# Trunk kernel: rework of the start-up phase, side-job order, early pair order, modulation sums, norm scratch, gate storage and pool sizes

A Trainium2 kernel in Tile, reviewed for correctness before it was run.

## The reference

~~~python
import math
import jax
import jax.numpy as jnp
from jax import lax
import numpy as np
D_MODEL = 1024
BATCH = 1
SEQ = 2048
DEPTH = 1
N_MIXERS = 3
EPS = 1e-6
CONV_WIDTH = 3
E_CONV = 2 * D_MODEL
HEAD_DIM = 64
ATT_HEADS = D_MODEL // HEAD_DIM
E_ATT = ATT_HEADS * HEAD_DIM
DILATION_PATTERNS = ((128, 1), (512, 4), (2048, 16))
N_DIL_GROUPS = len(DILATION_PATTERNS)
ATT_BLOCK = 128
REL_BUCKETS = 32
REL_MAX_DIST = 2048
NEG_INF = -1e30
E_SSM = D_MODEL
SSM_GROUP = 16
SSM_GROUPS = E_SSM // SSM_GROUP
SSM_STATE = 64
DT_MIN = 0.001
DT_MAX = 0.1
kernel_name = 'hybrid_conv_dilattn_s5_adaln_trunk'
def rmsnorm(x, g=None):
    xf = x.astype(jnp.float32)
    y = xf * lax.rsqrt(jnp.mean(xf * xf, axis=-1, keepdims=True) + EPS)
    if g is not None:
        y = y * g.astype(jnp.float32)
    return y.astype(x.dtype)
def ada_modulation(c, w, b):
    mod = jax.nn.silu(c) @ w + b
    shift, scale, gate = jnp.split(mod, 3, axis=-1)
    return shift[:, None, :], scale[:, None, :], gate[:, None, :]
def short_conv_mixer(h, w_in, conv_w, conv_b, w_out):
    u, gc, gb, z = jnp.split(h @ w_in, 4, axis=-1)
    v = gc * u
    conv = lax.conv_general_dilated(
        v, conv_w[:, None, :], window_strides=(1,), padding=[(CONV_WIDTH - 1, 0)],
        dimension_numbers=('NWC', 'WIO', 'NWC'), feature_group_count=v.shape[-1])
    y = gb * (conv + conv_b) * jax.nn.silu(z)
    return y @ w_out
def t5_bucket(dist):
    max_exact = REL_BUCKETS // 2
    d = np.maximum(dist, 0)
    ratio = np.log(np.maximum(d, 1) / max_exact) / math.log(REL_MAX_DIST / max_exact)
    large = np.minimum(max_exact + (ratio * (REL_BUCKETS - max_exact)).astype(np.int64), REL_BUCKETS - 1)
    return np.where(d < max_exact, d, large).astype(np.int32)
def dilated_window_attention(q, k, v, bias_h, window, dil):
    B, S, H, Dh = q.shape
    L = S // dil
    wsub = window // dil
    assert wsub <= ATT_BLOCK
    nb = -(-L // ATT_BLOCK)
    Lp = nb * ATT_BLOCK
    def to_sub(a):
        a = a.reshape(B, L, dil, H, Dh).transpose(0, 2, 1, 3, 4)
        a = jnp.pad(a, ((0, 0), (0, 0), (0, Lp - L), (0, 0), (0, 0)))
        return a.reshape(B, dil, nb, ATT_BLOCK, H, Dh)
    def with_prev(a):
        prev = jnp.pad(a[:, :, :-1], ((0, 0), (0, 0), (1, 0), (0, 0), (0, 0), (0, 0)))
        return jnp.concatenate([prev, a], axis=3)
    qb = to_sub(q)
    kw = with_prev(to_sub(k))
    vw = with_prev(to_sub(v))
    s = jnp.einsum('brnqhd,brnkhd->brnhqk', qb, kw).astype(jnp.float32) / math.sqrt(Dh)
    qi = np.arange(ATT_BLOCK)[:, None]
    ki = np.arange(2 * ATT_BLOCK)[None, :]
    dist = ATT_BLOCK + qi - ki
    in_band = (dist >= 0) & (dist <= wsub)
    first = in_band & (ki >= ATT_BLOCK)
    valid = np.concatenate([first[None], np.broadcast_to(in_band, (nb - 1,) + in_band.shape)], axis=0)
    bucket = t5_bucket(dist * dil)
    bias = jnp.transpose(bias_h[bucket], (2, 0, 1)).astype(jnp.float32)
    s = jnp.where(valid[None, None, :, None], s + bias, NEG_INF)
    m = jnp.max(s, axis=-1, keepdims=True)
    p = jnp.exp(s - m)
    den = jnp.sum(p, axis=-1)
    o = jnp.einsum('brnhqk,brnkhd->brnqhd', p.astype(vw.dtype), vw)
    o = o / jnp.swapaxes(den, -1, -2)[..., None]
    lse = jnp.swapaxes(m[..., 0] + jnp.log(den), -1, -2)
    o = o.reshape(B, dil, Lp, H, Dh)[:, :, :L].transpose(0, 2, 1, 3, 4).reshape(B, S, H, Dh)
    lse = lse.reshape(B, dil, Lp, H)[:, :, :L].transpose(0, 2, 1, 3).reshape(B, S, H)
    return o, lse
def dilated_attention_mixer(h, w_in, w_out, rel_bias):
    B, S, _ = h.shape
    proj = h @ w_in
    n_qkv = 3 * N_DIL_GROUPS * E_ATT
    qkv = proj[..., :n_qkv].reshape(B, S, N_DIL_GROUPS, 3, ATT_HEADS, HEAD_DIM)
    z = proj[..., n_qkv:]
    outs = []
    lses = []
    for g, (window, dil) in enumerate(DILATION_PATTERNS):
        o, lse = dilated_window_attention(
            qkv[:, :, g, 0], qkv[:, :, g, 1], qkv[:, :, g, 2],
            rel_bias[:, g * ATT_HEADS:(g + 1) * ATT_HEADS], window, dil)
        outs.append(o)
        lses.append(lse)
    wgt = jax.nn.softmax(jnp.stack(lses, axis=0), axis=0)
    o = jnp.einsum('gbsh,gbshd->bshd', wgt, jnp.stack(outs, axis=0).astype(jnp.float32))
    y = o.reshape(B, S, E_ATT).astype(h.dtype) * jax.nn.silu(z)
    return y @ w_out
def s5_mixer(h, w_in, log_dt, lambda_re, lambda_im, b_re, b_im, c_re, c_im, d_skip, w_glu, b_glu, w_out):
    B, S, _ = h.shape
    u, z = jnp.split(h @ w_in, 2, axis=-1)
    uf = u.astype(jnp.float32)
    ug = uf.reshape(B, S, SSM_GROUPS, SSM_GROUP)
    dt = jnp.exp(log_dt.astype(jnp.float32))[:, None]
    lr = lambda_re.astype(jnp.float32)
    li = lambda_im.astype(jnp.float32)
    mag = jnp.exp(lr * dt)
    ar = mag * jnp.cos(li * dt)
    ai = mag * jnp.sin(li * dt)
    inv = 1.0 / (lr * lr + li * li)
    qr = ((ar - 1.0) * lr + ai * li) * inv
    qi = (ai * lr - (ar - 1.0) * li) * inv
    br = b_re.astype(jnp.float32)
    bi = b_im.astype(jnp.float32)
    bbr = qr[..., None] * br - qi[..., None] * bi
    bbi = qr[..., None] * bi + qi[..., None] * br
    xr = jnp.einsum('bsgk,gpk->bsgp', ug, bbr)
    xi = jnp.einsum('bsgk,gpk->bsgp', ug, bbi)
    a_r = jnp.broadcast_to(ar[None, None], (1, S, SSM_GROUPS, SSM_STATE))
    a_i = jnp.broadcast_to(ai[None, None], (1, S, SSM_GROUPS, SSM_STATE))
    def combine(e1, e2):
        a1r, a1i, b1r, b1i = e1
        a2r, a2i, b2r, b2i = e2
        return (a2r * a1r - a2i * a1i, a2r * a1i + a2i * a1r,
                a2r * b1r - a2i * b1i + b2r, a2r * b1i + a2i * b1r + b2i)
    _, _, sr, si = lax.associative_scan(combine, (a_r, a_i, xr, xi), axis=1)
    y = (jnp.einsum('bsgp,gkp->bsgk', sr, c_re.astype(jnp.float32))
         - jnp.einsum('bsgp,gkp->bsgk', si, c_im.astype(jnp.float32)))
    y = y.reshape(B, S, E_SSM) + d_skip.astype(jnp.float32) * uf
    g = jax.nn.gelu(y)
    y = g * jax.nn.sigmoid(g @ w_glu.astype(jnp.float32) + b_glu.astype(jnp.float32))
    y = y.astype(h.dtype) * jax.nn.silu(z)
    return y @ w_out
def setup_inputs(seed: int = 0) -> dict:
    key = jax.random.key(seed)
    ks = iter(jax.random.split(key, 64))
    def nrm(shape, scale):
        return jax.random.normal(next(ks), shape, jnp.float32) * scale
    D = D_MODEL
    inp = {}
    inp['x'] = nrm((BATCH, SEQ, D), 1.0)
    inp['c'] = nrm((BATCH, D), 1.0)
    inp['rel_bias'] = nrm((REL_BUCKETS, N_DIL_GROUPS * ATT_HEADS), 0.1)
    inp['final_g'] = 1.0 + nrm((D,), 0.01)
    def ada(prefix):
        inp[prefix + 'ada_w'] = nrm((D, 3 * D), 0.5 * D ** -0.5)
        inp[prefix + 'ada_b'] = nrm((3 * D,), 0.01)
    def conv_layer(prefix):
        ada(prefix)
        inp[prefix + 'w_in'] = nrm((D, 4 * E_CONV), D ** -0.5)
        inp[prefix + 'conv_w'] = nrm((CONV_WIDTH, E_CONV), CONV_WIDTH ** -0.5)
        inp[prefix + 'conv_b'] = nrm((E_CONV,), 0.01)
        inp[prefix + 'w_out'] = nrm((E_CONV, D), E_CONV ** -0.5)
    conv_layer('l0_')
    ada('l1_')
    inp['l1_w_in'] = nrm((D, (3 * N_DIL_GROUPS + 1) * E_ATT), D ** -0.5)
    inp['l1_w_out'] = nrm((E_ATT, D), E_ATT ** -0.5)
    ada('l2_')
    inp['l2_w_in'] = nrm((D, 2 * E_SSM), D ** -0.5)
    inp['l2_log_dt'] = jax.random.uniform(next(ks), (SSM_GROUPS,), jnp.float32, math.log(DT_MIN), math.log(DT_MAX))
    inp['l2_lambda_re'] = -0.5 + nrm((SSM_GROUPS, SSM_STATE), 0.01)
    inp['l2_lambda_im'] = math.pi * jnp.arange(SSM_STATE, dtype=jnp.float32)[None, :] + nrm((SSM_GROUPS, SSM_STATE), 0.01)
    inp['l2_b_re'] = nrm((SSM_GROUPS, SSM_STATE, SSM_GROUP), (2 * SSM_GROUP) ** -0.5)
    inp['l2_b_im'] = nrm((SSM_GROUPS, SSM_STATE, SSM_GROUP), (2 * SSM_GROUP) ** -0.5)
    inp['l2_c_re'] = nrm((SSM_GROUPS, SSM_GROUP, SSM_STATE), SSM_STATE ** -0.5)
    inp['l2_c_im'] = nrm((SSM_GROUPS, SSM_GROUP, SSM_STATE), SSM_STATE ** -0.5)
    inp['l2_d_skip'] = nrm((E_SSM,), 1.0)
    inp['l2_w_glu'] = nrm((E_SSM, E_SSM), E_SSM ** -0.5)
    inp['l2_b_glu'] = nrm((E_SSM,), 0.01)
    inp['l2_w_out'] = nrm((E_SSM, D), E_SSM ** -0.5)
    conv_layer('l3_')
    return inp
def reference(x, c, rel_bias, final_g,
              l0_ada_w, l0_ada_b, l0_w_in, l0_conv_w, l0_conv_b, l0_w_out,
              l1_ada_w, l1_ada_b, l1_w_in, l1_w_out,
              l2_ada_w, l2_ada_b, l2_w_in, l2_log_dt, l2_lambda_re, l2_lambda_im,
              l2_b_re, l2_b_im, l2_c_re, l2_c_im, l2_d_skip, l2_w_glu, l2_b_glu, l2_w_out,
              l3_ada_w, l3_ada_b, l3_w_in, l3_conv_w, l3_conv_b, l3_w_out):
    mixers = (short_conv_mixer, dilated_attention_mixer, s5_mixer)
    layers = (
        (l0_ada_w, l0_ada_b, (l0_w_in, l0_conv_w, l0_conv_b, l0_w_out)),
        (l1_ada_w, l1_ada_b, (l1_w_in, l1_w_out, rel_bias)),
        (l2_ada_w, l2_ada_b, (l2_w_in, l2_log_dt, l2_lambda_re, l2_lambda_im, l2_b_re, l2_b_im,
                              l2_c_re, l2_c_im, l2_d_skip, l2_w_glu, l2_b_glu, l2_w_out)),
        (l3_ada_w, l3_ada_b, (l3_w_in, l3_conv_w, l3_conv_b, l3_w_out)),
    )
    for i in range(DEPTH):
        ada_w, ada_b, mix_params = layers[i]
        shift, scale, gate = ada_modulation(c, ada_w, ada_b)
        h = rmsnorm(x) * (1.0 + scale) + shift
        x = x + gate * mixers[i % N_MIXERS](h, *mix_params)
    return rmsnorm(x, final_g)
_drawn_inputs = setup_inputs
def setup_inputs(seed=0):
    import zlib
    import numpy as np
    out = dict(_drawn_inputs(seed))
    spreads = {}
    factors = {'final_g': 35.599, 'l0_ada_b': 5.339, 'l0_conv_b': 26.422}
    for name, (base, spread) in spreads.items():
        noise = np.random.default_rng([zlib.crc32(name.encode()), seed]).standard_normal(out[name].shape)
        drawn = base * np.exp(spread * noise) if base else spread * noise
        out[name] = jnp.asarray(drawn.astype(out[name].dtype))
    for name, factor in factors.items():
        out[name] = (out[name] * factor).astype(out[name].dtype)
    return out
~~~

## The kernel before

This version passed the check below.

~~~python
from contextlib import ExitStack
import concourse.bass as bass
import concourse.tile as tile
from concourse import mybir
from concourse.masks import make_identity
from concourse._compat import with_exitstack
F32 = mybir.dt.float32
F32R = mybir.dt.float32r
AF = mybir.ActivationFunctionType
ALU = mybir.AluOpType
P = 128
EPS = 1e-6
@with_exitstack
def trunk_kernel(ctx: ExitStack, tc: tile.TileContext, x, c, final_g, ada_w, ada_b,
                 w_in, conv_w, conv_b, w_out, out):
    nc = tc.nc
    S, D = x.shape
    E = w_out.shape[0]
    CW = conv_w.shape[0]
    KD = D // P
    KH = KD // 2
    NJ = E // P
    CH = 512
    NH = 2
    SH = S // NH
    ST = CH // P
    NG = 2 * NJ
    U, GC, GB, Z = range(4)
    const = ctx.enter_context(tc.tile_pool(name="const", bufs=1))
    opp = ctx.enter_context(tc.tile_pool(name="opp", bufs=32))
    wp = ctx.enter_context(tc.tile_pool(name="wp", bufs=6))
    rawp = ctx.enter_context(tc.tile_pool(name="rawp", bufs=4))
    sp = ctx.enter_context(tc.tile_pool(name="sp", bufs=4))
    elp = ctx.enter_context(tc.tile_pool(name="elp", bufs=11))
    small = ctx.enter_context(tc.tile_pool(name="small", bufs=4))
    psum = ctx.enter_context(tc.tile_pool(name="psum", bufs=8, space=bass.MemoryType.PSUM))
    dram = ctx.enter_context(tc.tile_pool(name="dram", bufs=1, space=bass.MemoryType.DRAM))
    def bank():
        return psum.tile([P, 512], F32, name="ps", tag="ps")
    def raw(name="raw"):
        return rawp.tile([P, D], F32, name=name, tag="raw")
    def el(name):
        return elp.tile([P, CH + CW - 1], F32, name=name, tag="el")
    def op(name, dt=F32R):
        return opp.tile([P, 2, CH], dt, name=name, tag="op")
    c_sb = const.tile([P, KD], F32, name="c_sb")
    nc.sync.dma_start(c_sb, c.rearrange("b (p r) -> (b p) r", p=P))
    sc = const.tile([P, KD], F32, name="sc")
    nc.scalar.activation(sc, c_sb, AF.Silu)
    ident = const.tile([P, P], F32, name="ident")
    make_identity(nc, ident)
    ones = const.tile([P, P], F32, name="ones")
    nc.vector.memset(ones, 1.0)
    ones_r = const.tile([P, P], F32R, name="ones_r")
    nc.vector.tensor_copy(ones_r, ones)
    nhalf = const.tile([P, 1], F32, name="nhalf")
    nc.vector.memset(nhalf, -0.5)
    tails = const.tile([P, NJ, CW - 1], F32, name="tails")
    nc.vector.memset(tails, 0.0)
    scale1 = const.tile([P, KD], F32, name="scale1")
    shift = const.tile([P, KD], F32, name="shift")
    gate = const.tile([P, D], F32, name="gate")
    cpar = const.tile([P, NJ, CW + 1], F32, name="cpar")
    y_d = dram.tile([NJ, P, S], F32, name="y_d")
    h_d = dram.tile([2, KD, P, CH], F32, name="h_d")
    op_d = dram.tile([7, KH, P, 2, CH], F32, name="op_d")
    def warm_up(ps, a, n):
        for _ in range(n):
            nc.tensor.matmul(ps[:, :a.shape[1]], lhsT=a[:, :P], rhs=a, start=True, stop=True)
    def square_sum(ss, src, h):
        nc.scalar.activation(el("sq")[:, :512], src, AF.Square, scale=float(D) ** -0.5,
                             accum_out=ss[:, h:h + 1])
    def rstd(ss):
        ms = small.tile([P, 1], F32, name="ms", tag="ms")
        nc.gpsimd.tensor_scalar(ms, ss[:, 0:1], ss[:, 1:2], EPS, ALU.add, ALU.add)
        rs = small.tile([P, 1], F32, name="rs", tag="rs")
        nc.gpsimd.tensor_tensor(rs, ms, nhalf, ALU.pow)
        return rs
    def sums():
        return small.tile([P, 2], F32, name="ss", tag="ss")
    def load_x(ci):
        xs = []
        for t in range(ci * ST, (ci + 1) * ST):
            a = op("xn", F32)
            nc.sync.dma_start(a.rearrange("p h n -> p (h n)"), x[t * P:(t + 1) * P, :])
            xs.append(a)
        return xs
    def norm_x(a):
        ss = sums()
        for h in range(2):
            square_sum(ss, a[:, h], h)
        nc.vector.tensor_scalar_mul(a, a, rstd(ss))
    def turn_x(xns, k):
        tp = bank()
        for t, a in enumerate(xns):
            nc.tensor.transpose(tp[:, t * P:(t + 1) * P], a[:, k // KH, k % KH * P:(k % KH + 1) * P], ident)
        return tp
    def make_h(a, tp, k):
        nc.scalar.activation(a, tp, AF.Identity, bias=shift[:, k:k + 1], scale=scale1[:, k:k + 1])
    def split(src, hi, lo, eng):
        nc.scalar.copy(hi, src)
        eng.tensor_sub(lo, src, hi.bitcast(F32))
    def split_op(src, eng=nc.vector):
        t = op("b")
        split(src, t[:, 0], t[:, 1], eng)
        return t
    ada_v = ada_w.rearrange("(p r) (t n) -> p r t n", p=P, t=3)
    MC = 2 * P
    AR = 2
    def mod_start(k):
        m = sp.tile([P, 2, MC], F32, name="mod", tag="sp")
        nc.vector.memset(m, 0.0)
        nc.sync.dma_start(m[0:1], ada_b.rearrange("(o t n) -> o t n", o=1, t=3)[:, 0:2, k * P:k * P + MC])
        return m
    def load_ada(k):
        tiles = []
        for r in range(0, KD, AR):
            a = op("ada", F32).rearrange("p r (t n) -> p r t n", t=2)
            for t in range(2):
                nc.sync.dma_start(a[:, :, t, :], ada_v[:, r:r + AR, t, k * P:k * P + MC])
            tiles.append(a)
        return tiles
    def mod_sum(m, tiles):
        for i, a in enumerate(tiles):
            for r in range(AR):
                nc.vector.scalar_tensor_tensor(m, a[:, r], sc[:, i * AR + r:i * AR + r + 1], m, ALU.mult, ALU.add)
    def mod_turn(m, k):
        ps = bank()
        for t in range(2):
            nc.tensor.matmul(ps[:, t:t + 1], lhsT=m[:, t, k % 2 * P:(k % 2 + 1) * P], rhs=ones[:, 0:1],
                             start=True, stop=True)
        nc.scalar.copy(shift[:, k:k + 1], ps[:, 0:1])
        nc.scalar.add(scale1[:, k:k + 1], ps[:, 1:2], 1.0)
    def make_gate():
        m = op("gate_m", F32).rearrange("p h n -> p (h n)")
        nc.vector.memset(m, 0.0)
        nc.sync.dma_start(m[0:1], ada_b.rearrange("(o t n) -> o t n", o=1, t=3)[:, 2, :])
        for r in range(KD):
            a = op("ada_g", F32).rearrange("p h n -> p (h n)")
            nc.sync.dma_start(a, ada_v[:, r, 2, :])
            nc.vector.scalar_tensor_tensor(m, a, sc[:, r:r + 1], m, ALU.mult, ALU.add)
            yield
        parts = [op("m_part").rearrange("p h n -> p (h n)") for _ in range(2)]
        split(m, *parts, nc.vector)
        yield
        for h in range(2):
            ps = bank()
            for n, a in enumerate(parts):
                nc.tensor.matmul(ps, lhsT=ones_r, rhs=a[:, h * 512:(h + 1) * 512], start=n == 0, stop=n == 1)
            nc.scalar.copy(gate[:, h * 512:(h + 1) * 512], ps)
            yield
    def make_conv():
        rs = []
        for h in range(E // D):
            r = raw("conv")
            cols = slice(h * D, (h + 1) * D)
            nc.sync.dma_start(r[0:CW, :], conv_w[:, cols])
            nc.sync.dma_start(r[CW:CW + 1, :], conv_b[cols].unsqueeze(0))
            rs.append(r)
        ps = bank()
        for j in range(NJ):
            i = j % KD
            nc.tensor.transpose(ps[:, j * (CW + 1):(j + 1) * (CW + 1)], rs[j // KD][:CW + 1, i * P:(i + 1) * P],
                                ident[:CW + 1, :CW + 1])
        nc.vector.tensor_copy(cpar.rearrange("p j w -> p (j w)"), ps[:, :NJ * (CW + 1)])
    w_view = w_in.rearrange("(k p) (q j n) -> p k q j n", p=P, q=4, j=NJ)
    OPERAND = {1: "A11", 2: "A12", 3: "S4", 4: "A22", 5: "S1", 6: "S2", 7: "S3"}
    def rows(g):
        return [(q, g // 2) for q in ((GC, GB) if g % 2 else (Z, U))]
    class Weights:
        def __init__(self, g, n=2):
            self.a = []
            for q, j in rows(g)[:n]:
                r = raw()
                nc.sync.dma_start(r.rearrange("p (k n) -> p k n", k=KD), w_view[:, :, q, j, :])
                self.a.append([r[:, h * CH:(h + 1) * CH] for h in range(2)])
            self.s = {}
        def sum(self, name):
            if name[0] == "A":
                return self.a[int(name[1]) - 1][int(name[2]) - 1]
            if name in self.s:
                return self.s[name]
            (a11, a12), (a21, a22) = self.a
            if name == "S1":
                d = sp.tile([P, CH], F32, name="s1", tag="sp")
                nc.gpsimd.tensor_add(d, a21, a22)
            elif name == "S2":
                s1 = self.sum("S1")
                d = sp.tile([P, CH], F32, name="s2", tag="sp")
                nc.gpsimd.tensor_sub(d, s1, a11)
            elif name == "S3":
                d = a21
                nc.gpsimd.tensor_sub(d, a11, a21)
            else:
                d = self.sum("S2")
                nc.gpsimd.tensor_sub(d, a12, d)
            self.s[name] = d
            return d
        def operand(self, p):
            t = wp.tile([P, 2, CH], F32R, name="w", tag="w")
            split(self.sum(OPERAND[p]), t[:, 0], t[:, 1], nc.vector)
            return t
    PASSES = ((1, 0), (0, 0), (0, 1))
    def product(ps, w, b, first, last):
        for k in range(KH):
            for n, (i, m) in enumerate(PASSES):
                nc.tensor.matmul(ps, lhsT=w[:, i, k * P:(k + 1) * P], rhs=b[k][:, m],
                                 start=first and k == 0 and n == 0, stop=k == KH - 1 and n == 2,
                                 skip_group_check=True)
    class Mixer:
        def __init__(self, hf, j):
            self.hf, self.j = hf, j
            self.sz, self.v, self.gc, self.gb = {}, {}, {}, {}
        def finish(self):
            j = self.j
            for ci in range(2):
                v = self.v[ci]
                left = tails[:, j, :] if ci == 0 else self.v[0][:, CH:CH + 2]
                nc.gpsimd.tensor_copy(v[:, 0:2], left)
                t = el("t")[:, :CH]
                nc.scalar.activation(t, v[:, 2:], AF.Identity, bias=cpar[:, j, 3:4], scale=cpar[:, j, 2:3])
                for w in (1, 0):
                    nc.vector.scalar_tensor_tensor(t, v[:, w:CH + w], cpar[:, j, w:w + 1], t, ALU.mult, ALU.add)
                nc.gpsimd.tensor_mul(t, t, self.sz[ci])
                nc.vector.tensor_mul(t, t, self.gb[ci])
                r0 = self.hf * SH + ci * CH
                nc.sync.dma_start(y_d[j, :, r0:r0 + CH], t)
                yield
            nc.gpsimd.tensor_copy(tails[:, j, :], self.v[1][:, CH:CH + 2])
    mixers = {}
    def mixer(hf, g):
        if (hf, g // 2) not in mixers:
            mixers[hf, g // 2] = Mixer(hf, g // 2)
        return mixers[hf, g // 2]
    class Pair:
        def __init__(self, hf, g):
            self.g, self.mx = g, mixer(hf, g)
            self.ps = {}
        def target(self, p):
            name = {1: "A", 2: "A", 6: "B", 7: "D", 4: "D", 5: "C", 3: "C"}[p]
            first = name not in self.ps
            if first:
                self.ps[name] = bank()
            return self.ps[name], first
        def run(self, p, w, bops):
            ps, first = self.target(p)
            product(ps, w, bops[p], first, True)
            self.take(p, ps)
        def keep_p1(self, a, eng=None):
            self.u = a
            (eng or nc.scalar.copy)(a, self.ps["A"])
        def take_c11(self, a=None):
            mx, ps = self.mx, self.ps["A"]
            if self.g % 2 == 0:
                mx.sz[0] = el("sz")[:, :CH] if a is None else a
                nc.scalar.activation(mx.sz[0], ps, AF.Silu)
            elif a is not None:
                mx.gc[0] = a
                nc.scalar.copy(a, ps)
            else:
                nc.vector.tensor_mul(mx.v[0][:, 2:], ps, mx.v[0][:, 2:])
        def take(self, p, ps):
            mx, b = self.mx, self.g % 2
            if p == 1:
                self.keep_p1(el("u")[:, :CH])
            elif p == 6:
                nc.vector.tensor_add(self.u, ps, self.u)
            elif p == 7:
                t = el("gb" if b else "v")
                if b:
                    self.c22 = mx.gb[1] = t[:, :CH]
                else:
                    mx.v[1] = t
                    self.c22 = t[:, 2:]
                nc.vector.tensor_add(self.c22, ps, self.u)
            elif p == 5:
                nc.vector.tensor_add(self.c22, ps, self.c22)
            elif p == 2:
                self.take_c11()
            elif p == 4:
                t = el("gb" if b else "v")
                if b:
                    c21 = mx.gb[0] = t[:, :CH]
                else:
                    mx.v[0] = t
                    c21 = t[:, 2:]
                nc.vector.tensor_add(c21, ps, self.u)
            else:
                nc.vector.tensor_add(self.u, ps, self.u)
                if b == 0:
                    mx.sz[1] = self.u
                    nc.scalar.activation(self.u, self.u, AF.Silu)
                else:
                    if 0 in mx.gc:
                        nc.vector.tensor_mul(mx.v[0][:, 2:], mx.gc[0], mx.v[0][:, 2:])
                    nc.vector.tensor_mul(mx.v[1][:, 2:], self.u, mx.v[1][:, 2:])
    ORDER = (1, 6, 7, 5, 2, 4, 3)
    EU = 3
    early = [Pair(0, g) for g in list(range(0, 2 * EU, 2)) + list(range(1, 2 * EU, 2))]
    for pr in early:
        pr.target(1)
    warm_up(early[-1].ps["A"], ones, 28)
    x0 = load_x(0)
    mods = [mod_start(k) for k in range(0, KD, 2)]
    def load_early(k):
        r = raw()[:, :2 * EU * P]
        for i, q in enumerate((Z, GC)):
            nc.sync.dma_start(r[:, i * EU * P:(i + 1) * EU * P].rearrange("p (j n) -> p j n", j=EU),
                              w_view[:, k, q, 0:EU, :])
        return r
    def split_early(r):
        hi, lo = [wp.tile([P, 2 * EU * P], F32R, name="we", tag="w") for _ in range(2)]
        split(r, hi, lo, nc.gpsimd)
        return hi, lo
    ada = load_ada(0)
    we = {k: load_early(k) for k in range(2)}
    for a in x0:
        norm_x(a)
    h0 = {}
    bops = {1: [], 2: []}
    def half_block(n):
        ts = [op("hr", F32) for _ in range(2)]
        return [ts[k // 2][:, k % 2] for k in range(KH)]
    b11, b21 = half_block("b11"), half_block("b21")
    for k in range(KD):
        if k % 2 == 0:
            mod_sum(mods[k // 2], ada)
            if k + 2 < KD:
                ada = load_ada(k + 2)
                for i in (k + 2, k + 3):
                    we[i] = load_early(i)
        mod_turn(mods[k // 2], k)
        tp = turn_x(x0, k)
        h = (b11 + b21)[k]
        make_h(h, tp, k)
        t = op("b")
        make_h(t[:, 0], tp, k)
        nc.vector.tensor_sub(t[:, 1], h, t[:, 0].bitcast(F32))
        bops[1 if k < KH else 2].append(t)
        w = split_early(we.pop(k))
        for n, (i, m) in enumerate(PASSES):
            for e, pr in enumerate(early):
                nc.tensor.matmul(pr.ps["A"], lhsT=w[i][:, e * P:(e + 1) * P], rhs=t[:, m],
                                 start=k == 0 and n == 0, stop=k % KH == KH - 1 and n == 2, skip_group_check=True)
        if k == KH - 1:
            keep = [op("keep", F32) for _ in range(2)]
            for e, pr in enumerate(early):
                a = keep[e // 2][:, e % 2] if e < 4 else el("u")[:, :CH]
                pr.keep_p1(a, nc.scalar.copy if e % 2 else nc.vector.tensor_copy)
    x1 = load_x(1)
    keep = op("keep", F32)
    for e, pr in enumerate(early):
        pr.take_c11(None if e < EU else keep[:, e - EU] if e < EU + 2 else el("gc")[:, :CH])
    for a in x1:
        norm_x(a)
    b12, b22 = half_block("b12"), half_block("b22")
    for k in range(KD):
        make_h((b12 + b22)[k], turn_x(x1, k), k)
    make_conv()
    both = (nc.vector, nc.gpsimd)
    def sums_of(k, b11, b12, b21, b22, t2):
        nc.vector.tensor_sub(b11, b12, b11)
        nc.vector.tensor_sub(t2, b22, b11)
    t2 = [sp.tile([P, CH], F32, name="t2", tag="sp") for _ in range(KH)]
    for k in range(KH):
        nc.vector.tensor_sub(b11[k], b12[k], b11[k])
        nc.vector.tensor_sub(t2[k], b22[k], b11[k])
    bops[6] = [split_op(t2[k], both[k % 2]) for k in range(KH)]
    for k in range(KH):
        both[k % 2].tensor_sub(b12[k], b22[k], b12[k])
    bops[7] = [split_op(b12[k], both[k % 2]) for k in range(KH)]
    bops[5] = [split_op(b11[k], both[k % 2]) for k in range(KH)]
    for k in range(KH):
        both[k % 2].tensor_sub(b21[k], b21[k], t2[k])
    bops[4] = [split_op(b21[k], both[k % 2]) for k in range(KH)]
    bops[3] = [split_op(b22[k], both[k % 2]) for k in range(KH)]
    def make_second():
        for ci in range(2):
            xs = load_x(2 + ci)
            yield
            for a in xs:
                norm_x(a)
                yield
            for k in range(KD):
                a = el("h2")[:, :CH]
                make_h(a, turn_x(xs, k), k)
                nc.sync.dma_start(h_d[ci, k], a)
                yield
        for k in range(KH):
            (b11, b21), (b12, b22) = ab = [op("hr", F32).rearrange("p h n -> h p n") for _ in range(2)]
            for ci in range(2):
                for i in range(2):
                    nc.sync.dma_start(ab[ci][i], h_d[ci, k + i * KH])
            yield
            def put(p, src):
                t = split_op(src)
                nc.sync.dma_start(op_d[p - 1, k], t.bitcast(F32))
            put(1, b11)
            yield
            put(2, b21)
            yield
            put(3, b22)
            yield
            t2 = el("t2")[:, :CH]
            nc.vector.tensor_sub(b11, b12, b11)
            put(5, b11)
            yield
            nc.vector.tensor_sub(t2, b22, b11)
            put(6, t2)
            yield
            nc.vector.tensor_sub(b12, b22, b12)
            put(7, b12)
            yield
            nc.vector.tensor_sub(b21, b21, t2)
            put(4, b21)
            yield
    work = [(0, g, p) for g in range(2 * EU) for p in ORDER if p not in (1, 2)]
    work += [(0, g, p) for g in range(2 * EU, NG) for p in ORDER]
    work += [(1, g, p) for g in range(NG) for p in ORDER]
    pairs = {(0, pr.g): pr for pr in early}
    weights, ready = {}, {}
    AHEAD = 4
    def prepare(n):
        if n >= len(work):
            return
        hf, g, p = work[n]
        for d in (0, 1):
            i = (hf * NG + g + d)
            if i < 2 * NG and i not in weights:
                weights[i] = Weights(i % NG)
        ready[n] = weights[hf * NG + g].operand(p)
    def side():
        yield from make_gate()
        yield from make_second()
    jobs = [side()]
    for n in range(AHEAD):
        prepare(n)
    second = {}
    for n, (hf, g, p) in enumerate(work):
        prepare(n + AHEAD)
        if (hf, g) not in pairs:
            pairs[hf, g] = Pair(hf, g)
        pr = pairs[hf, g]
        pr.run(p, ready.pop(n), second if hf else bops)
        if hf == 0 and g == NG - 1:
            i = ORDER.index(p)
            for q in ORDER[i:i + 1]:
                second[q] = []
                for k in range(KH):
                    t = op("b")
                    nc.sync.dma_start(t.bitcast(F32), op_d[q - 1, k])
                    second[q].append(t)
        if p == ORDER[-1]:
            del pairs[hf, g]
            weights.pop(hf * NG + g, None)
            if g % 2:
                jobs.insert(0, pr.mx.finish())
                del mixers[hf, g // 2]
        if n % 2 == 0 or len(jobs) > 1:
            while jobs:
                if next(jobs[0], StopIteration) is StopIteration:
                    jobs.pop(0)
                    continue
                break
    for j in jobs:
        for _ in j:
            pass
    wo = []
    def load_wo(j):
        r = raw()
        nc.sync.dma_start(r, w_out[j * P:(j + 1) * P, :])
        parts = [op("wo").rearrange("p h n -> p (h n)") for _ in range(2)]
        split(r, *parts, nc.vector)
        wo.append(parts)
    fg = [sp.tile([P, 512], F32, name="fg", tag="sp") for _ in range(2)]
    for h in range(2):
        nc.sync.dma_start(fg[h], final_g[h * 512:(h + 1) * 512].partition_broadcast(P))
    JQ = 4
    def load_y(t):
        parts = []
        for j0 in range(0, NJ, 2 * JQ):
            r = raw("yr").rearrange("p (j n) -> p j n", n=P)
            nc.sync.dma_start(r, y_d[j0:j0 + 2 * JQ, :, t * P:(t + 1) * P].rearrange("j p n -> p j n"))
            for i in range(2):
                hi = wp.tile([P, JQ, P], F32R, name="yh", tag="w")
                lo = elp.tile([P, JQ, P], F32R, name="yl", tag="el")
                split(r[:, i * JQ:(i + 1) * JQ], hi, lo, nc.vector)
                parts.append((hi, lo))
        return parts
    def mm_out(ps, parts, j, h):
        hi, lo = [a[:, j % JQ, :] for a in parts[j // JQ]]
        wh, wl = [a[:, h * 512:(h + 1) * 512] for a in wo[j]]
        for n, (a, b) in enumerate(((lo, wh), (hi, wh), (hi, wl))):
            nc.tensor.matmul(ps, lhsT=a, rhs=b, start=j == 0 and n == 0, stop=j == NJ - 1 and n == 2)
    def finish(t, banks):
        xa = raw("xa")
        nc.sync.dma_start(xa, x[t * P:(t + 1) * P, :])
        ss = sums()
        for h in range(2):
            cols = slice(h * 512, (h + 1) * 512)
            a = el("a")[:, :512]
            nc.vector.tensor_mul(a, banks[h], gate[:, cols])
            nc.gpsimd.tensor_add(xa[:, cols], xa[:, cols], a)
            square_sum(ss, xa[:, cols], h)
        rs = rstd(ss)
        for h in range(2):
            a = xa[:, h * 512:(h + 1) * 512]
            nc.vector.scalar_tensor_tensor(a, a, rs, fg[h], ALU.mult, ALU.mult)
            nc.sync.dma_start(out[t * P:(t + 1) * P, h * 512:(h + 1) * 512], a)
    NT = S // P
    blocks = [[0, 1]] + [[t] for t in range(2, NT)]
    ys = {t: load_y(t) for t in blocks[0]}
    for b, ts in enumerate(blocks):
        banks = {t: [bank() for _ in range(2)] for t in ts}
        for j in range(NJ):
            if j >= len(wo):
                load_wo(j)
            for t in ts:
                for h in range(2):
                    mm_out(banks[t][h], ys[t], j, h)
            if j == NJ // 2 and b + 1 < len(blocks):
                for t in blocks[b + 1]:
                    ys[t] = load_y(t)
        for t in ts:
            finish(t, banks[t])
_INS = ['x', 'c', 'final_g', 'l0_ada_w', 'l0_ada_b', 'l0_w_in', 'l0_conv_w', 'l0_conv_b', 'l0_w_out']
def build(shapes):
    import concourse.bacc as _bacc
    nc = _bacc.Bacc("TRN2", target_bir_lowering=False, num_devices=1)
    args = [nc.dram_tensor(f"in_{n}_dram", shapes[n], F32, kind="ExternalInput").ap() for n in _INS]
    args[0] = args[0].rearrange("b s d -> (b s) d")
    o = nc.dram_tensor("out_0_dram", shapes['x'], F32, kind="ExternalOutput").ap()
    with tile.TileContext(nc) as tc:
        trunk_kernel(tc, *args, o.rearrange("b s d -> (b s) d"))
    return nc
def kernel(**inputs):
    import numpy as _np
    from concourse.bass_utils import run_bass_kernel_spmd as _run
    arrays = {n: _np.ascontiguousarray(inputs[n]) for n in _INS}
    nc = build({n: a.shape for n, a in arrays.items()})
    r = _run(nc, [{f"in_{n}_dram": a for n, a in arrays.items()}], core_ids=[0])
    return r.results[0]["out_0_dram"]
~~~

## The change

The change shortens the start-up and keeps the tensor engine fed. The second token chunk is loaded before the first k loop and normalised and turned inside it, half of the modulation sum moves to matmuls, and elementwise work leaves gpsimd for vector. The first six pairs run in interleaved couples, the second half's operands are prepared before the gate, and the gate is parked in DRAM. The SBUF this frees goes to one more `opp` slot, `elp` gets one more slot too, and extra `yield`s give side-job loads time to land.

~~~diff
--- before.py
+++ after.py
@@ -26,13 +26,13 @@
     ST = CH // P
     NG = 2 * NJ
     U, GC, GB, Z = range(4)
     const = ctx.enter_context(tc.tile_pool(name="const", bufs=1))
-    opp = ctx.enter_context(tc.tile_pool(name="opp", bufs=32))
+    opp = ctx.enter_context(tc.tile_pool(name="opp", bufs=33))
     wp = ctx.enter_context(tc.tile_pool(name="wp", bufs=6))
     rawp = ctx.enter_context(tc.tile_pool(name="rawp", bufs=4))
     sp = ctx.enter_context(tc.tile_pool(name="sp", bufs=4))
-    elp = ctx.enter_context(tc.tile_pool(name="elp", bufs=11))
+    elp = ctx.enter_context(tc.tile_pool(name="elp", bufs=12))
     small = ctx.enter_context(tc.tile_pool(name="small", bufs=4))
     psum = ctx.enter_context(tc.tile_pool(name="psum", bufs=8, space=bass.MemoryType.PSUM))
     dram = ctx.enter_context(tc.tile_pool(name="dram", bufs=1, space=bass.MemoryType.DRAM))
     def bank():
@@ -58,39 +58,36 @@
     tails = const.tile([P, NJ, CW - 1], F32, name="tails")
     nc.vector.memset(tails, 0.0)
     scale1 = const.tile([P, KD], F32, name="scale1")
     shift = const.tile([P, KD], F32, name="shift")
-    gate = const.tile([P, D], F32, name="gate")
     cpar = const.tile([P, NJ, CW + 1], F32, name="cpar")
     y_d = dram.tile([NJ, P, S], F32, name="y_d")
     h_d = dram.tile([2, KD, P, CH], F32, name="h_d")
+    gate_d = dram.tile([2, P, 512], F32, name="gate_d")
     op_d = dram.tile([7, KH, P, 2, CH], F32, name="op_d")
     def warm_up(ps, a, n):
         for _ in range(n):
             nc.tensor.matmul(ps[:, :a.shape[1]], lhsT=a[:, :P], rhs=a, start=True, stop=True)
-    def square_sum(ss, src, h):
-        nc.scalar.activation(el("sq")[:, :512], src, AF.Square, scale=float(D) ** -0.5,
-                             accum_out=ss[:, h:h + 1])
+    def square_sum(src, scratch):
+        ss = small.tile([P, 1], F32, name="ss", tag="ss")
+        nc.scalar.activation(scratch, src, AF.Square, scale=float(D) ** -0.5, accum_out=ss)
+        return ss
     def rstd(ss):
         ms = small.tile([P, 1], F32, name="ms", tag="ms")
-        nc.gpsimd.tensor_scalar(ms, ss[:, 0:1], ss[:, 1:2], EPS, ALU.add, ALU.add)
+        nc.gpsimd.tensor_scalar_add(ms, ss, EPS)
         rs = small.tile([P, 1], F32, name="rs", tag="rs")
         nc.gpsimd.tensor_tensor(rs, ms, nhalf, ALU.pow)
         return rs
-    def sums():
-        return small.tile([P, 2], F32, name="ss", tag="ss")
     def load_x(ci):
         xs = []
         for t in range(ci * ST, (ci + 1) * ST):
             a = op("xn", F32)
             nc.sync.dma_start(a.rearrange("p h n -> p (h n)"), x[t * P:(t + 1) * P, :])
             xs.append(a)
         return xs
     def norm_x(a):
-        ss = sums()
-        for h in range(2):
-            square_sum(ss, a[:, h], h)
-        nc.vector.tensor_scalar_mul(a, a, rstd(ss))
+        scratch = raw("sq").rearrange("p (h n) -> p h n", h=2)
+        nc.vector.tensor_scalar_mul(a, a, rstd(square_sum(a, scratch)))
     def turn_x(xns, k):
         tp = bank()
         for t, a in enumerate(xns):
             nc.tensor.transpose(tp[:, t * P:(t + 1) * P], a[:, k // KH, k % KH * P:(k % KH + 1) * P], ident)
@@ -123,32 +120,44 @@
     def mod_sum(m, tiles):
         for i, a in enumerate(tiles):
             for r in range(AR):
                 nc.vector.scalar_tensor_tensor(m, a[:, r], sc[:, i * AR + r:i * AR + r + 1], m, ALU.mult, ALU.add)
-    def mod_turn(m, k):
+    def mod_turn(m, tiles, k):
         ps = bank()
+        cols = slice(k % 2 * P, (k % 2 + 1) * P)
         for t in range(2):
-            nc.tensor.matmul(ps[:, t:t + 1], lhsT=m[:, t, k % 2 * P:(k % 2 + 1) * P], rhs=ones[:, 0:1],
-                             start=True, stop=True)
+            todo = [(a[:, r, t, cols], sc[:, (KD // AR - len(tiles) + i) * AR + r:][:, :1])
+                    for i, a in enumerate(tiles) for r in range(AR)] + [(m[:, t, cols], ones[:, 0:1])]
+            for n, (a, b) in enumerate(todo):
+                nc.tensor.matmul(ps[:, t:t + 1], lhsT=a, rhs=b, start=n == 0, stop=n == len(todo) - 1)
         nc.scalar.copy(shift[:, k:k + 1], ps[:, 0:1])
         nc.scalar.add(scale1[:, k:k + 1], ps[:, 1:2], 1.0)
     def make_gate():
         m = op("gate_m", F32).rearrange("p h n -> p (h n)")
         nc.vector.memset(m, 0.0)
         nc.sync.dma_start(m[0:1], ada_b.rearrange("(o t n) -> o t n", o=1, t=3)[:, 2, :])
-        for r in range(KD):
-            a = op("ada_g", F32).rearrange("p h n -> p (h n)")
-            nc.sync.dma_start(a, ada_v[:, r, 2, :])
-            nc.vector.scalar_tensor_tensor(m, a, sc[:, r:r + 1], m, ALU.mult, ALU.add)
-            yield
+        loaded = []
+        for r in range(KD + 1):
+            if r < KD:
+                a = op("ada_g", F32).rearrange("p h n -> p (h n)")
+                nc.sync.dma_start(a, ada_v[:, r, 2, :])
+                loaded.append((a, r))
+                yield
+            if r > 0:
+                a, i = loaded.pop(0)
+                nc.vector.scalar_tensor_tensor(m, a, sc[:, i:i + 1], m, ALU.mult, ALU.add)
+                yield
         parts = [op("m_part").rearrange("p h n -> p (h n)") for _ in range(2)]
         split(m, *parts, nc.vector)
+        yield
         yield
         for h in range(2):
             ps = bank()
             for n, a in enumerate(parts):
                 nc.tensor.matmul(ps, lhsT=ones_r, rhs=a[:, h * 512:(h + 1) * 512], start=n == 0, stop=n == 1)
-            nc.scalar.copy(gate[:, h * 512:(h + 1) * 512], ps)
+            g = el("gate")[:, :512]
+            nc.scalar.copy(g, ps)
+            nc.sync.dma_start(gate_d[h], g)
             yield
     def make_conv():
         rs = []
         for h in range(E // D):
@@ -182,19 +191,19 @@
                 return self.s[name]
             (a11, a12), (a21, a22) = self.a
             if name == "S1":
                 d = sp.tile([P, CH], F32, name="s1", tag="sp")
-                nc.gpsimd.tensor_add(d, a21, a22)
+                nc.vector.tensor_add(d, a21, a22)
             elif name == "S2":
                 s1 = self.sum("S1")
                 d = sp.tile([P, CH], F32, name="s2", tag="sp")
-                nc.gpsimd.tensor_sub(d, s1, a11)
+                nc.vector.tensor_sub(d, s1, a11)
             elif name == "S3":
                 d = a21
-                nc.gpsimd.tensor_sub(d, a11, a21)
+                nc.vector.tensor_sub(d, a11, a21)
             else:
                 d = self.sum("S2")
-                nc.gpsimd.tensor_sub(d, a12, d)
+                nc.vector.tensor_sub(d, a12, d)
             self.s[name] = d
             return d
         def operand(self, p):
             t = wp.tile([P, 2, CH], F32R, name="w", tag="w")
@@ -309,79 +318,88 @@
                               w_view[:, k, q, 0:EU, :])
         return r
     def split_early(r):
         hi, lo = [wp.tile([P, 2 * EU * P], F32R, name="we", tag="w") for _ in range(2)]
-        split(r, hi, lo, nc.gpsimd)
+        split(r, hi, lo, nc.vector)
         return hi, lo
-    ada = load_ada(0)
+    def half_block(n):
+        ts = [op("hr", F32) for _ in range(2)]
+        return [ts[k // 2][:, k % 2] for k in range(KH)]
+    ada = {0: load_ada(0)}
     we = {k: load_early(k) for k in range(2)}
     for a in x0:
         norm_x(a)
-    h0 = {}
-    bops = {1: [], 2: []}
-    def half_block(n):
-        ts = [op("hr", F32) for _ in range(2)]
-        return [ts[k // 2][:, k % 2] for k in range(KH)]
-    b11, b21 = half_block("b11"), half_block("b21")
+    ada[2] = load_ada(2)
+    x1 = load_x(1)
+    h0, h1 = [], []
+    bops = {1: [], 2: [], 6: []}
+    keep = {}
+    def kept(e, name):
+        if early[e].g < 2 or name == "c11" and early[e].g % 2 == 0:
+            return el("keep")[:, :CH]
+        if not keep.get("n", 0) % 2:
+            keep["t"] = op("keep", F32)
+        keep["n"] = keep.get("n", 0) + 1
+        return keep["t"][:, 1 - keep["n"] % 2]
+    t2 = []
     for k in range(KD):
         if k % 2 == 0:
-            mod_sum(mods[k // 2], ada)
-            if k + 2 < KD:
-                ada = load_ada(k + 2)
-                for i in (k + 2, k + 3):
+            mod_sum(mods[k // 2], ada[k][:2])
+            if 0 < k < KD - 2:
+                ada[k + 2] = load_ada(k + 2)
+            for i in (k + 2, k + 3):
+                if i < KD:
                     we[i] = load_early(i)
-        mod_turn(mods[k // 2], k)
+        mod_turn(mods[k // 2], ada[k // 2 * 2][2:], k)
         tp = turn_x(x0, k)
-        h = (b11 + b21)[k]
-        make_h(h, tp, k)
+        if k % KH == 0:
+            h0 += half_block("h0")
+        make_h(h0[k], tp, k)
         t = op("b")
-        make_h(t[:, 0], tp, k)
-        nc.vector.tensor_sub(t[:, 1], h, t[:, 0].bitcast(F32))
+        nc.vector.tensor_copy(t[:, 0], h0[k])
+        nc.vector.tensor_sub(t[:, 1], h0[k], t[:, 0].bitcast(F32))
         bops[1 if k < KH else 2].append(t)
         w = split_early(we.pop(k))
         for n, (i, m) in enumerate(PASSES):
             for e, pr in enumerate(early):
                 nc.tensor.matmul(pr.ps["A"], lhsT=w[i][:, e * P:(e + 1) * P], rhs=t[:, m],
                                  start=k == 0 and n == 0, stop=k % KH == KH - 1 and n == 2, skip_group_check=True)
         if k == KH - 1:
-            keep = [op("keep", F32) for _ in range(2)]
             for e, pr in enumerate(early):
-                a = keep[e // 2][:, e % 2] if e < 4 else el("u")[:, :CH]
-                pr.keep_p1(a, nc.scalar.copy if e % 2 else nc.vector.tensor_copy)
-    x1 = load_x(1)
-    keep = op("keep", F32)
+                pr.keep_p1(kept(e, "p1"), nc.scalar.copy if e % 2 else nc.vector.tensor_copy)
+        if k == 0:
+            for a in x1:
+                norm_x(a)
+        if k % KH == 0:
+            h1 += half_block("h1")
+        make_h(h1[k], turn_x(x1, k), k)
+        if k < KH:
+            nc.vector.tensor_sub(h0[k], h1[k], h0[k])
+        else:
+            t2.append(sp.tile([P, CH], F32, name="t2", tag="sp"))
+            nc.vector.tensor_sub(t2[-1], h1[k], h0[k - KH])
+            bops[6].append(split_op(t2[-1]))
     for e, pr in enumerate(early):
-        pr.take_c11(None if e < EU else keep[:, e - EU] if e < EU + 2 else el("gc")[:, :CH])
-    for a in x1:
-        norm_x(a)
-    b12, b22 = half_block("b12"), half_block("b22")
-    for k in range(KD):
-        make_h((b12 + b22)[k], turn_x(x1, k), k)
+        pr.take_c11(kept(e, "c11"))
     make_conv()
-    both = (nc.vector, nc.gpsimd)
-    def sums_of(k, b11, b12, b21, b22, t2):
-        nc.vector.tensor_sub(b11, b12, b11)
-        nc.vector.tensor_sub(t2, b22, b11)
-    t2 = [sp.tile([P, CH], F32, name="t2", tag="sp") for _ in range(KH)]
+    t1, b21, b12, b22 = h0[:KH], h0[KH:], h1[:KH], h1[KH:]
     for k in range(KH):
-        nc.vector.tensor_sub(b11[k], b12[k], b11[k])
-        nc.vector.tensor_sub(t2[k], b22[k], b11[k])
-    bops[6] = [split_op(t2[k], both[k % 2]) for k in range(KH)]
+        nc.vector.tensor_sub(b12[k], b22[k], b12[k])
+    bops[7] = [split_op(a) for a in b12]
+    bops[5] = [split_op(a) for a in t1]
     for k in range(KH):
-        both[k % 2].tensor_sub(b12[k], b22[k], b12[k])
-    bops[7] = [split_op(b12[k], both[k % 2]) for k in range(KH)]
-    bops[5] = [split_op(b11[k], both[k % 2]) for k in range(KH)]
-    for k in range(KH):
-        both[k % 2].tensor_sub(b21[k], b21[k], t2[k])
-    bops[4] = [split_op(b21[k], both[k % 2]) for k in range(KH)]
-    bops[3] = [split_op(b22[k], both[k % 2]) for k in range(KH)]
+        nc.vector.tensor_sub(b21[k], b21[k], t2[k])
+    bops[4] = [split_op(a) for a in b21]
+    bops[3] = [split_op(a) for a in b22]
     def make_second():
         for ci in range(2):
             xs = load_x(2 + ci)
             yield
+            yield
             for a in xs:
                 norm_x(a)
                 yield
+            yield
             for k in range(KD):
                 a = el("h2")[:, :CH]
                 make_h(a, turn_x(xs, k), k)
                 nc.sync.dma_start(h_d[ci, k], a)
@@ -391,8 +409,9 @@
             for ci in range(2):
                 for i in range(2):
                     nc.sync.dma_start(ab[ci][i], h_d[ci, k + i * KH])
             yield
+            yield
             def put(p, src):
                 t = split_op(src)
                 nc.sync.dma_start(op_d[p - 1, k], t.bitcast(F32))
             put(1, b11)
@@ -413,9 +432,20 @@
             yield
             nc.vector.tensor_sub(b21, b21, t2)
             put(4, b21)
             yield
-    work = [(0, g, p) for g in range(2 * EU) for p in ORDER if p not in (1, 2)]
+    wo = []
+    def load_wo(j):
+        r = raw()
+        nc.sync.dma_start(r, w_out[j * P:(j + 1) * P, :])
+        parts = [op("wo").rearrange("p h n -> p (h n)") for _ in range(2)]
+        split(r, *parts, nc.vector)
+        wo.append(parts)
+    def begin_out():
+        for j in range(2):
+            load_wo(j)
+            yield
+    work = [(0, g + d, p) for g in range(0, 2 * EU, 2) for p in ORDER if p not in (1, 2) for d in range(2)]
     work += [(0, g, p) for g in range(2 * EU, NG) for p in ORDER]
     work += [(1, g, p) for g in range(NG) for p in ORDER]
     pairs = {(0, pr.g): pr for pr in early}
     weights, ready = {}, {}
@@ -429,10 +459,10 @@
             if i < 2 * NG and i not in weights:
                 weights[i] = Weights(i % NG)
         ready[n] = weights[hf * NG + g].operand(p)
     def side():
+        yield from make_second()
         yield from make_gate()
-        yield from make_second()
     jobs = [side()]
     for n in range(AHEAD):
         prepare(n)
     second = {}
@@ -441,8 +471,10 @@
         if (hf, g) not in pairs:
             pairs[hf, g] = Pair(hf, g)
         pr = pairs[hf, g]
         pr.run(p, ready.pop(n), second if hf else bops)
+        if (hf, g, p) == (1, NG - 3, 1):
+            jobs.append(begin_out())
         if hf == 0 and g == NG - 1:
             i = ORDER.index(p)
             for q in ORDER[i:i + 1]:
                 second[q] = []
@@ -464,46 +496,41 @@
                 break
     for j in jobs:
         for _ in j:
             pass
-    wo = []
-    def load_wo(j):
-        r = raw()
-        nc.sync.dma_start(r, w_out[j * P:(j + 1) * P, :])
-        parts = [op("wo").rearrange("p h n -> p (h n)") for _ in range(2)]
-        split(r, *parts, nc.vector)
-        wo.append(parts)
-    fg = [sp.tile([P, 512], F32, name="fg", tag="sp") for _ in range(2)]
-    for h in range(2):
-        nc.sync.dma_start(fg[h], final_g[h * 512:(h + 1) * 512].partition_broadcast(P))
     JQ = 4
     def load_y(t):
         parts = []
         for j0 in range(0, NJ, 2 * JQ):
             r = raw("yr").rearrange("p (j n) -> p j n", n=P)
             nc.sync.dma_start(r, y_d[j0:j0 + 2 * JQ, :, t * P:(t + 1) * P].rearrange("j p n -> p j n"))
             for i in range(2):
-                hi = wp.tile([P, JQ, P], F32R, name="yh", tag="w")
-                lo = elp.tile([P, JQ, P], F32R, name="yl", tag="el")
+                if j0 == 0:
+                    w = wp.tile([P, 2, JQ, P], F32R, name="yw", tag="w")
+                    hi, lo = w[:, 0], w[:, 1]
+                else:
+                    hi, lo = [elp.tile([P, JQ, P], F32R, name="ye", tag="el") for _ in range(2)]
                 split(r[:, i * JQ:(i + 1) * JQ], hi, lo, nc.vector)
                 parts.append((hi, lo))
         return parts
     def mm_out(ps, parts, j, h):
         hi, lo = [a[:, j % JQ, :] for a in parts[j // JQ]]
         wh, wl = [a[:, h * 512:(h + 1) * 512] for a in wo[j]]
         for n, (a, b) in enumerate(((lo, wh), (hi, wh), (hi, wl))):
             nc.tensor.matmul(ps, lhsT=a, rhs=b, start=j == 0 and n == 0, stop=j == NJ - 1 and n == 2)
+    fg = [sp.tile([P, 512], F32, name="fg", tag="sp") for _ in range(2)]
+    gate = [sp.tile([P, 512], F32, name="gate", tag="sp") for _ in range(2)]
+    for h in range(2):
+        nc.sync.dma_start(fg[h], final_g[h * 512:(h + 1) * 512].partition_broadcast(P))
+        nc.sync.dma_start(gate[h], gate_d[h])
     def finish(t, banks):
         xa = raw("xa")
         nc.sync.dma_start(xa, x[t * P:(t + 1) * P, :])
-        ss = sums()
         for h in range(2):
-            cols = slice(h * 512, (h + 1) * 512)
             a = el("a")[:, :512]
-            nc.vector.tensor_mul(a, banks[h], gate[:, cols])
-            nc.gpsimd.tensor_add(xa[:, cols], xa[:, cols], a)
-            square_sum(ss, xa[:, cols], h)
-        rs = rstd(ss)
+            nc.vector.tensor_mul(a, banks[h], gate[h])
+            nc.vector.tensor_add(xa[:, h * 512:(h + 1) * 512], xa[:, h * 512:(h + 1) * 512], a)
+        rs = rstd(square_sum(xa, raw("sq")))
         for h in range(2):
             a = xa[:, h * 512:(h + 1) * 512]
             nc.vector.scalar_tensor_tensor(a, a, rs, fg[h], ALU.mult, ALU.mult)
             nc.sync.dma_start(out[t * P:(t + 1) * P, h * 512:(h + 1) * 512], a)
~~~

## The check

The check is the build for the chip, then a run in the instruction-level simulator with its race detector on. The run must end, and the outputs must be finite and agree with the reference within bounds. The ways it can end:

A. it passes
B. a data race: two accesses to the same memory (SBUF, PSUM or DRAM) that nothing orders, a PSUM bank conflict among them
C. a semaphore race: a wait that different increments can meet, or an increment or clear that is not ordered with a wait and can change what the wait sees
D. deadlock or hang: instructions wait on each other for ever, whether the build finds the cycle, the simulator stops, or the run times out
E. NaN or inf turns up in an output or on the way
F. wrong values: finite, but they differ from the reference by more than the check allows
G. a read of memory that was never written or still holds another tile's data, or an access out of bounds
H. the build refuses the kernel: no space, an operand or instruction that the hardware rules do not allow, or a check of the builder such as low-precision accumulation
I. the chip stops the program with an error

## The review, before the run

**SBUF space.** `opp` takes 33 × 4096 B, `wp` 24 KiB, `rawp` 16 KiB, `sp` 8 KiB and `elp` 12 × 2080 B. `small` and `const` add about 2.4 KiB. The sum is about 211.7 kB per partition. The Trainium skill's SBUF page gives about 208 KiB (212,992 B) usable, so it fits with roughly 1.2 kB to spare.

**Modulation.** `mod_sum` covers rows 0–3 from `ada[k][:2]`. `mod_turn` indexes `sc` at `(4 - 2 + i) * 2 + r`, which gives 4–7, then adds `m` against ones. The two column groups share a bank but run one after the other, so the second start clears no open sum. Safe.

**Algebra.** `h0[k] = h1[k] - h0[k]` is t1, and `t2 = h1[k] - h0[k - KH]` is b22 − t1. Both match the old code, and `t` reads `h0[k]` before the overwrite. Safe.

**Start-up slots.**
- PSUM holds six early banks plus two rotating ones.
- `sp` holds `mods` and `t2` together and never exceeds four.
- `raw` peaks at four, because `sq` takes the slot that `we[0]` leaves.
- `opp` peaks near 31 before the main loop.

**Tail.** `fg` and `gate` use four `sp` slots. `begin_out` adds four `opp` tiles to 28. `gate_d` is a tracked DRAM tile. Safe.

**Main loop, `opp`: least trusted.** When it starts, `bops` holds 7 × 4 = 28 tiles, all needed until g = 31. `kept` adds three more:
- K0 holds `u` of g = 2 and 4.
- K1 holds `u` of g = 3 and 5.
- K2 holds `gc` of g = 3 and 5.

That is 31 of 33 slots, so two are free. Every keep tile has a half belonging to g = 4 or 5. K1 and K2 are released only after the take of (g=5, p=3) at n = 29. K0 waits for `finish` of j = 2, which is later still.

`side()` now runs `make_second` first. At n = 0 it calls `xs = load_x(2 + ci)`, which needs four `opp` tiles together because `turn_x(xs, k)` reads all four. `xs[0]` and `xs[1]` take the free slots. `xs[2]` and `xs[3]` must wait for n = 29 or later.

The side-job steps fall as follows:
- n = 4, 6, 8 and 11: `norm_x` of the four tiles (n = 9 and 10 go to `finish` of j = 0)
- n = 14: the first `el("h2")`

Tiles of one tag are first written in code order, which closes two cycles:

1. **`raw`.** `norm_x(xs[2])` at n = 8 first-writes `raw("sq")` from `xs[2]`. `Weights(5)` is created by `prepare(20)` at n = 16, so its raw tiles queue behind that `sq`. `xs[2]` needs K1 or K2 released, that needs (5,3), that needs `Weights(5)`, and that waits for the `sq` that reads `xs[2]`.
2. **`el`.** `el("h2")` at n = 14 needs `xs[2]` and `xs[3]`. The `el("v")` of (2,4) at n = 16 and `el("gb")` of (3,4) at n = 17 come after it in tag order. Without them neither couple g = 2/3 nor g = 4/5 finishes, so no keep tile is released.

Reordering other ready work breaks neither cycle, since no remaining user of a keep tile can run.

The old order avoided this. `make_gate` ran first and needed no `el` or `raw` tile. Its keep tile for `gc` of g = 1 and 3 came free at n = 19. `load_x(2)` came at about n = 22 with three slots available, and the fourth tile was normalised only after `finish` of j = 2.

**Weights interleave.** `prepare(1)` creates `Weights(2)` while weights 0 and 1 hold all four raw slots. Its load waits for weights 0, whose splits do not depend on it. This alone is harmless.

The expected failure is the build finding a slot deadlock, before any value is computed.

Chances: A 9%, B 1%, C 1%, D 80%, E 1%, F 2%, G 1%, H 4%, I 1%.

Forecast: D.

## The result

The version deadlocked.

~~~text
DeadlockException: Deadlock detected!
Tile xn_907 (needed by I-908, InstDMACopy from kernel.py::84) is waiting for a slot of tag 'op' of pool 'opp' (bufs=33); all of that tag's slots are held by b_260, b_345, b_418, b_469, b_554, b_589, b_611, b_644, b_670, b_703, b_725, b_758, b_800, b_803, b_806, b_809, b_812, b_815, b_818, b_821, b_828, b_831, b_834, b_837, b_840, b_843, b_846, b_849, keep_496, keep_501, keep_769, xn_903, xn_905.
If the tiles on a line above must be live at the same time, raise bufs= for their tag or give some of them another tag.
  line 567, in kernel: nc = build({n: a.shape for n, a in arrays.items()})
  line 560, in build: with tile.TileContext(nc) as tc:
~~~

## The repair

A later version passed the same check. Against the failing version:

~~~diff
--- before.py
+++ after.py
@@ -462,7 +462,7 @@
     def side():
         yield from make_second()
         yield from make_gate()
-    jobs = [side()]
+    jobs = []
     for n in range(AHEAD):
         prepare(n)
     second = {}
@@ -472,6 +472,8 @@
             pairs[hf, g] = Pair(hf, g)
         pr = pairs[hf, g]
         pr.run(p, ready.pop(n), second if hf else bops)
+        if (hf, g, p) == (0, 2 * EU, 1):
+            jobs.append(side())
         if (hf, g, p) == (1, NG - 3, 1):
             jobs.append(begin_out())
         if hf == 0 and g == NG - 1:
~~~

## Which parts matter

Each of these was run through the same check:

- only the part of the repair at lines 465 to 465 (from `jobs = [side()]`) of the failing version: produced NaN or inf ("NonfiniteError: op_d_104 has 131072 nan elements, 100%")
- only the part of the repair at lines 475 to 475 (from `if (hf, g, p) == (1, NG - 3, 1):`) of the failing version: deadlocked, as before

## Why

**The slots.** When the main loop starts, `bops` holds 28 tiles of tag `op`: 7 operands of 4. The message lists exactly 28 `b_` tiles. Their last readers come in pair 31 of the first half.

Three `keep` tiles come on top, made by `kept`:
- The first holds `u` of pairs 2 and 4.
- The second holds `u` of pairs 3 and 5.
- The third holds the `gc` values of pairs 3 and 5.

That is 31 of `bufs=33`, so two slots are free.

**Code order.** The keep tiles are written in the start-up. `jobs = [side()]` with `yield from make_second()` first puts `xs = load_x(2 + ci)` in the step at n = 0. It asks for four `op` tiles. Two fit (`xn_903`, `xn_905`), and the third, `xn_907`, is the waiter.

The holders' last readers are traced later. The second and third keep tiles are last read by (5, 3), which is n = 29 of the interleaved `work`. The first is last read by `finish` of j = 2, because `mx.sz[1] = self.u`. So the waiter comes first in code order, and its slot depends on readers that come after it.

**Why those readers cannot run.** Two queues formed by tag order lie between them.
- At n = 8, `norm_x(xs[2])` first-writes `raw("sq")` by reading `xs[2]`. `Weights(5)` is made by `prepare(20)` at n = 16, so its `raw` tiles come behind that `sq`, and pair 5 needs them.
- At n = 14, `a = el("h2")[:, :CH]` needs all four `xs`. The `el` tiles of (2, 4) at n = 16 and (3, 4) at n = 17 come behind it, as does that of (4, 7) at n = 22, which (5, 3) reads.

Either one closes the cycle. The message names only tag `op`, so it does not show which cycle was met.

**The repair.** `jobs = []` keeps the side work out of the first 30 trips. `if (hf, g, p) == (0, 2 * EU, 1):` appends it at n = 30, the first item of pair 6. `finish` of j = 2 was put into `jobs` at n = 29 and stands in front of it. It takes the steps at n = 30 and n = 31, so `load_x(2)` is traced at n = 32, after every reader of a keep tile. Then 28 + 4 = 32 of 33 slots suffice. The demand comes after the release, which cures the fault rather than silencing the check.

**The parts.** Both are needed. The added `append` alone leaves the early start in place and deadlocked as before.

`jobs = []` alone got past the deadlock, but `side()` never ran. `op_d` was then never written. The 131072 NaN elements equal one `[P, 2, CH]` block of 128 × 2 × 512.

**Not settled.** Several parts of the change bear on the counts above, among them `make_second` before `make_gate`, the interleaved `work`, and the regrouping of the keep tiles. Without the interleaving (5, 3) would still be n = 29. No run tries them singly. Restoring gate-first order is not run. The tool's hint to raise `bufs=` is not run either. Two more slots are 8192 B per partition, against about 1.2 kB spare by the review's count.

## On a chip

This program never reaches a chip, because the exception is raised inside `build`, on leaving `tile.TileContext(nc)`. If the same circular waits were written by hand as semaphore waits, they would hang: the Trainium skill's page on debugging hangs lists an unsatisfiable set of semaphore waits among the causes.

## The review in hindsight

The forecast was right, and the tool's list of holders matches the review's count: 28 operands, three keep tiles and two `xn` tiles, with the third `xn` waiting. The deciding step was to work out which pairs share each keep tile ("Every keep tile has a half belonging to g = 4 or 5"). It then set the release at n = 29 against the request at n = 0. A shortage alone is only a wait, and the review went on to find the `raw` and `el` queues that turn it into a cycle.

One sentence is too strong: "no remaining user of a keep tile can run". Before n = 14, (2, 6) and (3, 6) also use keep tiles, and neither queue blocks them. What cannot run is the readers that would release a tile. The forecast does not depend on it.

## What to carry to other kernels

When a background job is moved earlier, count the slots of every tag it uses at its new starting point, with the holders that are still live there and the trip at which each is released. Two values in halves of one tile hold its slot until the later value is finished, so pair values that end together. A shortage becomes a deadlock when something needed for the release waits, for data or in tag order, behind a tile of the waiting job; look for that in every tag the job writes. After delaying a job, check that it is still started somewhere: here, removing the early start alone left `op_d` unwritten.
